# A change to a kernel

A Trainium2 kernel in raw Bass. Each change is traced through the code before it is run; then its result is given, and at the end why.

## The inputs

From the reference program:

~~~python
D_MODEL = 1024
BATCH = 1
SEQ = 256
DEPTH = 2
HEAD_DIM = 64
A_HEADS = 8
A_KV_HEADS = 2
A_WIDTH = A_HEADS * HEAD_DIM
A_KV_WIDTH = A_KV_HEADS * HEAD_DIM
IDX_HEADS = 4
IDX_DIM = 64
IDX_SCALE = (IDX_HEADS * IDX_DIM) ** -0.5
TOPK_MAX = 256
POOL_WINDOWS = (2, 4, 8, 16)
POOL_GROUP = 128
POOL_WIDTH = POOL_GROUP * len(POOL_WINDOWS)
EVEN_MIX_WIDTH = A_WIDTH + POOL_WIDTH
EVEN_IN_COLS = A_WIDTH + 2 * A_KV_WIDTH + IDX_HEADS * IDX_DIM + IDX_DIM + IDX_HEADS + POOL_WIDTH
C_HEADS = 16
C_WIDTH = C_HEADS * HEAD_DIM
D_FF = -(-8 * D_MODEL // (3 * 256)) * 256
N_EVEN = (DEPTH + 1) // 2
N_ODD = DEPTH // 2
Q_BLOCK = 128
EPS = 1e-6
DEPTH_2 = 1
RET_HEADS = 4
RET_DK = 128
RET_DV = 256
RET_CHUNK = 128
ROPE_BASE = 10000.0
MOBA_HEADS = 8
MOBA_DH = 64
MOBA_BLOCK = 256
MOBA_TOPK = 3
MOBA_QBLOCK = 64
FFN_HIDDEN = ((8 * D_MODEL + 3 * 256 - 1) // (3 * 256)) * 256
RET_QK = RET_HEADS * RET_DK
RET_V = RET_HEADS * RET_DV
MOBA_W = MOBA_HEADS * MOBA_DH
RMS_EPS = 1e-6
def setup_inputs(seed=0):
    out = dict(first_inputs(seed))
    for name, value in second_inputs(seed + 1).items():
        if name != "x":
            out[name + "_2"] = value
    return out
def setup_inputs(seed=0):
    import zlib
    import numpy as np
    out = dict(_drawn_inputs(seed))
    spreads = {}
    factors = {'ev_q_norm_g': 5.926,
     'ev_k_norm_g': 5.84,
     'norm1_w_2': 6.104,
     'q_norm_w_2': 8.0,
     'k_norm_w_2': 8.0,
     'norm2_w_2': 5.477}
    for name, (base, spread) in spreads.items():
        noise = np.random.default_rng([zlib.crc32(name.encode()), seed]).standard_normal(out[name].shape)
        drawn = base * np.exp(spread * noise) if base else spread * noise
        out[name] = __import__('jax').numpy.asarray(drawn.astype(out[name].dtype))
    for name, factor in factors.items():
        out[name] = (out[name] * factor).astype(out[name].dtype)
    return out
~~~

## The kernel

This version passes the check below. Parts that the changes do not touch are left out, as marked.

~~~python
from contextlib import ExitStack
import concourse.bass as bass
from concourse import mybir
import numpy as np
F32 = mybir.dt.float32
F32R = mybir.dt.float32r
ALU = mybir.AluOpType
ACT = mybir.ActivationFunctionType
AX_X = mybir.AxisListType.X
P = 128
SEQ = 256
NT = SEQ // P
D = 1024
KD = D // P
HD = 64
# ... lines 16 to 21 left out
IDX_HEADS = 4
IDX_SCALE = (IDX_HEADS * HD) ** -0.5
QK_SCALE = HD ** -0.5
RET_HEADS = 4
# ... lines 26 to 29 left out
TRI = P + SEQ
UNIT = 2048
RING = 3
SETS = SET_A, SET_B, SET_C = (0, 1), (2, 3), (4, 5)
# ... lines 34 to 39 left out
LAST_COLS, LAST_BANK = 256, 7
# ... lines 41 to 43 left out
def next_pair(p):
    return PAIRS[PAIRS.index(p) + 1]
def pair_before(p):
    return PAIRS[PAIRS.index(p) - 1]
# ... lines 48 to 67 left out
def constants():
# ... lines 69 to 80 left out
    src, dst = t[:, None], t[None, :]
    bands = []
    for w in (2, 4, 8, 16):
        full = np.where((dst >= src) & (dst - src < w), 1.0 / np.minimum(dst + 1, w), 0.0) - np.eye(SEQ)
# ... lines 85 to 88 left out
    for h in range(RET_HEADS):
        full = np.where(dst >= src, np.exp(np.maximum(dst - src, 0) * lg[h]), 0.0)
# ... lines 91 to 98 left out
def program(nc, x, norm_mix_g, norm_ffn_g, ev_w_in, ev_w_out, ev_q_norm_g, ev_k_norm_g, ev_pool_w,
# ... lines 100 to 119 left out
    KI_COLS = HD + IDX_HEADS
    ki, kvqi = (wide_src(w0, 1024, KI_COLS, k0) for k0 in (0, 4)), (wide_src(w0, 512, 512, k0) for k0 in (0, 4))
    FIRST_KVQI, U_KVQI = 1, 2
    units += [src for both in zip(ki, kvqi) for src in both]
    U_POOL = add_wide(w0, 1024 + KI_COLS)
# ... lines 125 to 127 left out
    U_QKV = [add_wide(od_w_qkv[0], 1024 * part + 512 * half)
             for part, half in ((0, 0), (1, 0), (0, 1), (1, 1), (2, 0), (2, 1))]
# ... lines 130 to 165 left out
    with ExitStack() as ctx:
# ... lines 167 to 171 left out
        high = sb("high", [P, RING, UNIT], F32R)
        low = sb("low", [P, RING, UNIT], F32R)
        xs = sb("xs", [P, NT, D])
        xn = sb("xn", [P, NT, D])
        xh = sb("xh", [P, KD, SEQ], F32R)
        xl = sb("xl", [P, KD, SEQ], F32R)
        mh = sb("mh", [P, KD, SEQ], F32R)
        ml = sb("ml", [P, KD, SEQ], F32R)
# ... lines 180 to 189 left out
        psum = ctx.enter_context(nc.psum_tensor("psum", [P, 8, 512], F32))
# ... lines 191 to 216 left out
        first_gain = sb("first_gain", [P, KD])
        gn_stats = sb("gn_stats", [P, NT, RET_HEADS, 6])
        FIRST_XT_BANKS = (4, 0, 1, 5, 6, 7, 2, 3)
        FIRST_GAIN_BANK = FIRST_XT_BANKS[KD - 1]
# ... lines 221 to 239 left out
        f_x = XT2.rearrange("p (k n) -> p k n", k=KD)
# ... lines 241 to 246 left out
        e_kw = take(SEQ)[0:KI_COLS, :]
# ... lines 248 to 287 left out
        m_x = arena[:, take.at:take.at + UNIT].rearrange("p (k n) -> p k n", k=KD)
# ... lines 289 to 301 left out
        first_xT, first_high, first_low = sem("first_xT"), sem("first_high"), sem("first_low")
        first_half_in = [sem(f"first_half_in{i}") for i in range(2)]
        first_half_high, first_half_low = sem("first_half_high"), sem("first_half_low")
        small_in = sem("small_in")
        landed = [sem(f"landed{i}") for i in range(RING)]
        high_ready, low_ready, unit_used = sem("high_ready"), sem("low_ready"), sem("unit_used")
# ... lines 308 to 356 left out
        def bank(b, c0=0, c1=512):
            return psum[:, b, c0:c1]
# ... lines 359 to 371 left out
        def first_xT_out(kk):
            return bank(FIRST_XT_BANKS[kk], 0, SEQ)
        HALVED = (FIRST_KVQI, U_KVQI + 1)
        def slot_tile(ring, n, k, cols):
            return ring[:, n % RING, k * cols:(k + 1) * cols]
# ... lines 377 to 391 left out
        def chunk_done(eng, unit, t):
            if t:
                eng.wait_ge(unit_used, unit + 2)
# ... lines 395 to 399 left out
        def step_done(eng, f, c, t):
            if t:
                eng.wait_ge(unit_used, U_FFN[f] + FFN_AT["U", c, 1] + 1)
            else:
                ss = step_set(c)
                before = sum(1 for u, s, _ in wide_chunks if s == ss and u < U_FFN[f])
                eng.wait_ge(wide_ready[ss], before + ((len(PLAIN) - 1) * f + PLAIN.index(c) if c else f + 1))
        def step_set(c):
            return 0 if c else 2
        def plain_seq(f, c):
            return len(PLAIN) * f + PLAIN.index(c)
        def down_seq(f, c):
            return FSTEPS * f + DOWN_SEQ[c]
        def pair_seq(f, p):
            return len(PAIRS) * f + PAIRS.index(p)
# ... lines 415 to 418 left out
        def sums_made(f, p, i):
            return len(DVE_SUMS) * pair_seq(f, p) + DVE_SUMS.index(i) + 1
        def p2_unit(j):
            return U_P2[0] + j + (3 if j >= 2 * P2_PAIR + 4 else 0)
        def b12_block(p):
            return XT1 if PAIRS.index(p) % 2 else X12
        def t1_block(p):
            return X12 if PAIRS.index(p) % 2 else XT1
# ... lines 427 to 430 left out
        def landed_count(n):
            m = RING_AT[n]
            return 32 * (m // RING + 1) - 16 * sum(1 for u in HALVED if u <= n and u % RING == m % RING)
# ... lines 434 to 453 left out
        def _(sp):
            def ring_slot_free(n):
                m = RING_AT[n]
                if m >= RING:
                    sp.wait_ge(low_ready, RING_UNITS[m - RING] + 1)
                return m % RING
            def load(n):
                r = ring_slot_free(n)
                for k0, cols, src in units[n]:
                    rows = src.shape[0] // P
                    dst = raw[:, r, k0 * cols:(k0 + rows) * cols].rearrange("p (k c) -> p k c", k=rows)
                    done = first_half_in[HALVED.index(n)] if n in HALVED and k0 == 0 else landed[r]
                    sp.dma_start(dst, src.rearrange("(k p) c -> p k c", p=P)).then_inc(done, 16)
            def up_quarter(f, dst, c, second, done):
                dst = dst.rearrange("p (k c) -> p k c", k=4)
                for j in range(2):
                    src = FFN_W[f][j][second * 4 * P:(second + 1) * 4 * P, c * FC:(c + 1) * FC]
                    sp.dma_start(dst[:, :, j * FC:(j + 1) * FC], src.rearrange("(k p) c -> p k c", p=P)).then_inc(done, 16)
            def load_up(f, c, second):
                r = ring_slot_free(U_FFN[f] + FFN_AT["U", c, second])
                up_quarter(f, raw[:, r, :], c, second, landed[r])
# ... lines 475 to 479 left out
            def load_ffn(f):
                n0 = U_FFN[f]
                p = FIRST_PAIR
                def low_is_made(*unit):
                    sp.wait_ge(low_ready, n0 + FFN_AT[unit] + 1)
# ... lines 485 to 500 left out
                sp.wait_ge(low_ready, ARENA_FREE[f])
# ... lines 502 to 549 left out
            while n < N_UNITS:
                if n in ga_block_read:
                    sp.wait_ge(ga_t_ready, ga_block_read[n])
                if n == U_GA[1]:
                    sp.wait_ge(logits_ready, 8)
                    dst = GA_X12.rearrange("p (k c) -> p k c", k=4)
                    for k0, cols, src in wide_src(W2, GA_COLS[1], 512, 0):
                        sp.dma_start(dst[:, k0:k0 + 2, :], src.rearrange("(k p) c -> p k c", p=P)).then_inc(ga_b12_in, 16)
                if not in_ring(n) and n in U_GA.values():
                    n += 1
                elif n in U_FFN:
                    load_ffn(U_FFN.index(n))
# ... lines 562 to 570 left out
        def _(pool):
# ... lines 572 to 602 left out
            def split_low(n):
                pool.wait_ge(high_ready, n + 1)
                pool.wait_ge(low_ready, n)
                nc.gpsimd.tensor_tensor(low[:, n % RING, :], raw[:, n % RING, :], high[:, n % RING, :].bitcast(F32), ALU.subtract
                                        ).then_inc(low_ready, 1)
# ... lines 608 to 637 left out
            dst = GA_X12.rearrange("p (k c) -> p k c", k=4)
            for k0, cols, src in wide_src(W2, GA_COLS[1], 512, 4):
                pool.dma_start(dst[:, k0:k0 + 2, :], src.rearrange("(k p) c -> p k c", p=P), accum_op=ALU.add).then_inc(ga_t3_in, 16)
# ... lines 641 to 650 left out
        def _(act):
            def split_high(n):
# ... lines 653 to 655 left out
                cols = sum(s.shape[0] // P * c for _, c, s in units[n]) if units[n] else UNIT
                act.wait_ge(landed[r], landed_count(n))
                if n >= RING:
                    act.wait_ge(unit_used, n - RING + 1)
                nc.scalar.activation(high[:, n % RING, 0:cols], raw[:, r, 0:cols], ACT.Copy).then_inc(high_ready, 1)
            def block_high(n, src):
                act.wait_ge(unit_used, n - RING + 1)
                nc.scalar.activation(high[:, n % RING, :], src, ACT.Copy).then_inc(high_ready, 1)
            def split_high_halves(n):
                i, r = HALVED.index(n), n % RING
                act.wait_ge(first_half_in[i], 16)
                if n >= RING:
                    act.wait_ge(unit_used, n - RING + 1)
                nc.scalar.activation(high[:, r, 0:UNIT // 2], raw[:, r, 0:UNIT // 2], ACT.Copy).then_inc(first_half_high, 1)
                act.wait_ge(landed[r], 32 * (n // RING + 1) - 16)
                nc.scalar.activation(high[:, r, UNIT // 2:], raw[:, r, UNIT // 2:], ACT.Copy).then_inc(high_ready, 1)
            def x_high(k, e, dst=xh, amid={}):
                for t in range(NT):
                    for q in range(2):
# ... lines 675 to 677 left out
                        nc.scalar.activation(dst[:, 4 * q:4 * q + 4, t * P:(t + 1) * P],
# ... lines 679 to 702 left out
            def headT_copy(event, dst, src, gain):
                act.wait_ge(headT_ready, event)
                nc.scalar.activation(dst, src, ACT.Copy, scale=gain).then_inc(headT_copied, 1)
            def copy_chunk(unit, t, dst, done, k, func=ACT.Copy):
                chunk_done(act, unit, t)
                scale = x_rstd(k, t)
                nc.scalar.activation(dst, bank(SETS[chunk_set(unit)][t]), func, scale=scale).then_inc(done, 1)
# ... lines 710 to 735 left out
            def ffn(f):
# ... lines 737 to 744 left out
                def hiddenT(c):
                    s = DOWN_SEQ[c]
                    act.wait_ge(hiddenT_ready, down_seq(f, c) + 1)
                    if s >= 2:
                        act.wait_ge(unit_used, n0 + FFN_AT["D", DOWNS[s - 2]] + 1)
                    nc.scalar.activation(gh[:, s % 2], bank(6).rearrange("p (k n) -> p k n", k=2), ACT.Copy).then_inc(gh_ready, 1)
                def up(c, second):
                    split_high(n0 + FFN_AT["U", c, second])
                def down(c):
                    split_high(n0 + FFN_AT["D", c])
                def pair_product_done(p, i):
                    act.wait_ge(unit_used, n0 + FFN_AT["P", p, i] + 1)
# ... lines 757 to 799 left out
                act.wait_ge(rstd_ready, 2 * NORMS.index(FFN_NORM[f]) + 2)
# ... lines 801 to 890 left out
            act.dma_start(gains[0:KD, 0:P], NORM_G[0].rearrange("(k p) -> k p", k=KD)).then_inc(first_gain_in, 16)
            def first_x_high(kk):
                act.wait_ge(first_xT, kk + 1)
                nc.scalar.activation(xh[:, kk, :], first_xT_out(kk), ACT.Copy, scale=first_gain[:, kk:kk + 1]
                                     ).then_inc(first_high, 1)
# ... lines 896 to 900 left out
            split_high_halves(FIRST_KVQI)
# ... lines 902 to 911 left out
            act.wait_ge(unit_used, 3)
            nc.scalar.activation(e_kw, psum[0:KI_COLS, KW_BANK, 0:SEQ], ACT.Copy).then_inc(kw_copied, 1)
            split_high(4)
            act.wait_ge(rstd_ready, 2)
            for t in range(NT):
                act.wait_ge(kw_ready, 1)
                kw = bank(KW_T_BANK, t * P, t * P + KI_COLS)
# ... lines 919 to 921 left out
                nc.scalar.activation(idx_w[:, t, :], kw[:, HD:KI_COLS], ACT.Copy, scale=x_rstd(0, t)
# ... lines 923 to 1030 left out
            def ga_done(i):
                act.wait_ge(unit_used, U_GA[i] + 1)
            def ga_gate(t, half, src, scale):
                nc.scalar.activation(gate_a[:, t, half * 512:(half + 1) * 512], src, ACT.Sigmoid, scale=scale).then_inc(gates_ready, 1)
            r0, r1 = x_rstd(4, 0), x_rstd(4, 1)
            for j in range(2 * len(U_P2)):
                c, last = divmod(j, 2)
                if j == 18:
                    ga_done(1)
                    act.wait_ge(low_ready, U_GA[5] + 1)
# ... lines 1041 to 1052 left out
                if j == 20:
# ... lines 1054 to 1056 left out
                    act.wait_ge(low_ready, U_GA[7] + 1)
# ... lines 1058 to 1074 left out
                if last:
# ... lines 1076 to 1087 left out
                    elif c >= 9:
                        half = c - 11
                        if half == 0:
                            act.wait_ge(rscore_ready, RET_HEADS)
                        for t in range(NT):
                            copy_chunk(unit, t, gate_b[:, t, half * 512:(half + 1) * 512], gates_ready, 4, ACT.Sigmoid)
# ... lines 1094 to 1121 left out
            for t in range(NT):
                for q in range(2):
                    act.wait_ge(retT_ready, 2 * t + q + 1)
                    nc.scalar.activation(xh[:, 4 * q:4 * q + 4, t * P:(t + 1) * P],
# ... lines 1126 to 1139 left out
        def _(dve):
            def split_low(n):
                if n >= N_UNITS:
                    return
                cols = sum(s.shape[0] // P * c for _, c, s in units[n]) if units[n] else UNIT
                dve.wait_ge(high_ready, n + 1)
                nc.vector.tensor_tensor(low[:, n % RING, 0:cols], raw[:, RING_AT[n] % RING, 0:cols],
                                        high[:, n % RING, 0:cols].bitcast(F32), ALU.subtract).then_inc(low_ready, 1)
            def block_low(n, src):
                dve.wait_ge(high_ready, n + 1)
                nc.vector.tensor_tensor(low[:, n % RING, :], src, high[:, n % RING, :].bitcast(F32), ALU.subtract
                                        ).then_inc(low_ready, 1)
            def split_low_halves(n):
                i, r = HALVED.index(n), n % RING
                dve.wait_ge(first_half_high, i + 1)
                nc.vector.tensor_tensor(low[:, r, 0:UNIT // 2], raw[:, r, 0:UNIT // 2], high[:, r, 0:UNIT // 2].bitcast(F32),
                                        ALU.subtract).then_inc(first_half_low, 1)
                dve.wait_ge(high_ready, n + 1)
                nc.vector.tensor_tensor(low[:, r, UNIT // 2:], raw[:, r, UNIT // 2:], high[:, r, UNIT // 2:].bitcast(F32),
                                        ALU.subtract).then_inc(low_ready, 1)
            def split_low_quarter(n, i):
                dve.wait_ge(high_ready, n + 1)
                c = slice(i * UNIT // 4, (i + 1) * UNIT // 4)
                ins = nc.vector.tensor_tensor(low[:, n % RING, c], raw[:, RING_AT[n] % RING, c], high[:, n % RING, c].bitcast(F32),
                                              ALU.subtract)
                if i == 3:
                    ins.then_inc(low_ready, 1)
            def half(h):
                return slice(h * 512, (h + 1) * 512)
            def x_low(k, t, q, hi=xh, lo=xl):
# ... lines 1170 to 1173 left out
            def x_parts(k, add, scale, hi=xh, lo=xl, amid={}):
# ... lines 1175 to 1186 left out
            def tall_done(unit, end, t, h):
                if t and h:
                    dve.wait_ge(unit_used, end)
                else:
                    dve.wait_ge(tall_part, 3 * (TALLS[unit] - 1) + 2 * t + h + 1)
            def residual(unit, end, banks):
                def add(t, h):
                    tall_done(unit, end, t, h)
                    nc.vector.tensor_tensor(xs[:, t, half(h)], bank(banks[2 * t + h]), xs[:, t, half(h)], ALU.add
                                            ).then_inc(x_added, 1)
                return add
            def gained(k, e):
                def scale(t, h):
                    dve.wait_ge(x_added, 4 * (e - 1) + 2 * t + h + 1)
                    dve.wait_ge(gains_in, 16 * e)
                    nc.vector.tensor_tensor(xn[:, t, half(h)], xs[:, t, half(h)], gains[:, half(h)], ALU.mult).then_inc(xn_ready, 1)
# ... lines 1203 to 1212 left out
            def head_scale(e, src, dst, heads, k):
                dve.wait_ge(head_rs_ready, e + 1)
                return nc.vector.scalar_tensor_tensor(out=dst, in0=src, scalar=x_rstd(k, e % 2), in1=heads, op0=ALU.mult, op1=ALU.mult)
# ... lines 1216 to 1249 left out
            def ffn(f):
                n0 = U_FFN[f]
                r0, r1 = x_rstd(FFN_NORM[f], 0), x_rstd(FFN_NORM[f], 1)
                def gated(c, t):
                    dve.wait_ge(silu_ready, 2 * plain_seq(f, c) + t + 1)
                    if c:
                        dve.wait_ge(hiddenT_ready, down_seq(f, PLAIN[PLAIN.index(c) - 1]) + 1)
# ... lines 1257 to 1264 left out
                def up(c, second):
                    split_low(n0 + FFN_AT["U", c, second])
# ... lines 1267 to 1271 left out
                def pair_product_done(p, i):
                    dve.wait_ge(unit_used, n0 + FFN_AT["P", p, i] + 1)
                def low_done(p, i):
                    dve.wait_ge(low_ready, n0 + FFN_AT["P", p, i] + 1)
# ... lines 1276 to 1293 left out
                def x_sums():
# ... lines 1295 to 1297 left out
                    nc.vector.tensor_tensor(f_x[:, :, 0:P], f_x[:, :, 0:P], bank(7, 0, P).unsqueeze(1).to_broadcast([P, KD, P]), ALU.mult
# ... lines 1299 to 1331 left out
                dve.wait_ge(rstd_ready, 2 * NORMS.index(FFN_NORM[f]) + 2)
# ... lines 1333 to 1441 left out
            def first_x_low(kk):
                dve.wait_ge(first_high, kk + 1)
                nc.vector.scalar_tensor_tensor(out=xl[:, kk, :], in0=first_xT_out(kk), scalar=first_gain[:, kk:kk + 1],
                                               in1=xh[:, kk, :].bitcast(F32), op0=ALU.mult, op1=ALU.subtract
                                               ).then_inc(first_low, 1)
            dve.wait_ge(first_gain_T, 1)
            nc.vector.tensor_copy(first_gain[:], bank(FIRST_GAIN_BANK, 0, KD)).then_inc(first_gain_ready, 1)
# ... lines 1449 to 1454 left out
            split_low_halves(FIRST_KVQI)
# ... lines 1456 to 1488 left out
            def topk_scores(t):
                cols, mask, score = topk(t)
# ... lines 1491 to 1494 left out
            def topk_rounds(t, rounds):
                cols, mask, score = topk(t)
# ... lines 1497 to 1499 left out
            def topk_mask(t):
                cols, mask, score = topk(t)
                hit = e_hit[:, 0:(t + 1) * P]
                step(nc.vector.tensor_scalar(hit, score, TAKEN, -MASKED, ALU.is_equal, ALU.mult))
                nc.vector.scalar_tensor_tensor(out=selbias[:, cols], in0=hit, scalar=MASKED, in1=mask, op0=ALU.add, op1=ALU.add
# ... lines 1505 to 1524 left out
            dve.wait_ge(low_ready, U_EOUT + 1)
# ... lines 1526 to 1578 left out
            def qk_scale(half, f):
                unit = U_QKV[2 * half + f]
                dst = (o_qT, o_kT)[f][:, half].rearrange("p (m j) t -> p m j t", m=2)
                dve.wait_ge(rbc_copied, 1)
                for m in range(2):
                    chunk_done(dve, unit, m)
                    nc.vector.tensor_tensor(dst[:, m], bank(SETS[chunk_set(unit)][m]).rearrange("p (j t) -> p j t", j=2),
# ... lines 1586 to 1610 left out
            def mx_sums():
                dve.wait_ge(mx_rbc, 1)
                dve.wait_ge(mx_copied, 4)
                nc.vector.tensor_tensor(m_x[:, :, 0:P], m_x[:, :, 0:P], bank(5, 0, P).unsqueeze(1).to_broadcast([P, KD, P]), ALU.mult
# ... lines 1615 to 1634 left out
            def ga_done(i):
                dve.wait_ge(unit_used, U_GA[i] + 1)
# ... lines 1637 to 1645 left out
            for j in range(2 * len(U_P2)):
                c, last = divmod(j, 2)
                if j == 18:
                    b21 = ga_raw(2)
                    dve.wait_ge(low_ready, U_GA[6] + 1)
# ... lines 1651 to 1699 left out
                if last and c in (3, 4):
# ... lines 1701 to 1703 left out
                    for t in range(NT):
                        chunk_done(dve, unit, t)
                        src = bank(SETS[s][t]).rearrange("p (h x d) -> p h x d", h=RET_HEADS, x=2)
                        dst = r_tok[:, t, c - 3, :].rearrange("p (h x d) -> p h x d", h=RET_HEADS, x=2)
# ... lines 1708 to 1711 left out
                        for x in range(2):
                            nc.vector.scalar_tensor_tensor(out=dst[:, :, x, :], in0=src[:, :, x, :], scalar=x_rstd(4, t), in1=spread(0, x),
# ... lines 1714 to 1744 left out
            for t in range(NT):
                for q in range(2):
                    dve.wait_ge(ret_high, 2 * t + q + 1)
                    s = (slice(None), slice(4 * q, 4 * q + 4), slice(t * P, (t + 1) * P))
                    nc.vector.tensor_tensor(xl[s], bank(2 + 2 * t + q).rearrange("p (k n) -> p k n", k=4),
                                            xh[s].bitcast(F32), ALU.subtract).then_inc(ret_low, 1)
# ... lines 1751 to 1753 left out
            for t in range(NT):
                for h in range(2):
                    tall_done(U_MOBA, U_RET, t, h)
                    nc.vector.tensor_tensor(gate_b[:, t, half(h)], bank(TALL_ENDS[2 * t + h]), gate_b[:, t, half(h)], ALU.mult
# ... lines 1758 to 1760 left out
            def gate(t, h):
                tall_done(U_RET, U_WO, t, h)
                nc.vector.tensor_tensor(gate_a[:, t, half(h)], bank(TALL_MID[2 * t + h]), gate_a[:, t, half(h)], ALU.mult
                                        ).then_inc(a_gated, 1)
            def mix(t, h):
# ... lines 1766 to 1768 left out
                nc.vector.tensor_tensor(xn[:, t, half(h)], gate_a[:, t, half(h)], gate_b[:, t, half(h)], ALU.add
# ... lines 1770 to 1776 left out
            first, second = xs[:, 1, 512:512 + LAST_COLS], xs[:, 1, 512 + LAST_COLS:D]
            dve.wait_ge(unit_used, U_FFN[2] + FFN_UNITS - 1)
            nc.vector.tensor_tensor(second, bank(TALL_MID[3], LAST_COLS, 512), second, ALU.add).then_inc(last_read, 1)
# ... lines 1780 to 1783 left out
            dve.wait_ge(unit_used, U_FFN[2] + FFN_UNITS)
            dve.wait_ge(last_read, 1)
            nc.vector.tensor_tensor(second, bank(LAST_BANK, 0, 512 - LAST_COLS), second, ALU.add).then_inc(x_added, 1)
        @block.tensor
        def _(pe):
            def three_products(out, n, k, cols, sh, sl, c0, c1, start, stop):
                wh, wl = slot_tile(high, n, k, cols)[:, c0:c1], slot_tile(low, n, k, cols)[:, c0:c1]
                nc.tensor.matmul(out, sh, wh, start=start, stop=False, skip_group_check=True)
                nc.tensor.matmul(out, sh, wl, start=False, stop=False, skip_group_check=True)
                return nc.tensor.matmul(out, sl, wh, start=False, stop=stop, skip_group_check=True)
            def with_high(out, n, k, cols, sh, sl, c0, c1, start):
                wh = slot_tile(high, n, k, cols)[:, c0:c1]
                nc.tensor.matmul(out, sh, wh, start=start, stop=False, skip_group_check=True)
                nc.tensor.matmul(out, sl, wh, start=False, stop=False, skip_group_check=True)
            def with_low(out, n, k, cols, sh, c0, c1, stop):
                return nc.tensor.matmul(out, sh, slot_tile(low, n, k, cols)[:, c0:c1], start=False, stop=stop, skip_group_check=True)
            def wait_x(k, t, q):
                pe.wait_ge(xl_ready, nth_low(k, t, q))
            def wide_unit(n, second, banks, cols, done, xk=None, mid=None, free=(), bank_free=None):
                halved = n in HALVED
                def x_tile(kk, t):
                    return slice(None), kk, slice(t * P, (t + 1) * P)
                def high_products(t):
                    for q, v in free:
                        pe.wait_ge(q, v - 1 + t)
                    if bank_free is not None:
                        pe.wait_ge(*bank_free[t])
                    if xk is not None:
                        wait_x(xk, t, second)
                    if t == 0:
                        if halved:
                            pe.wait_ge(first_half_high, HALVED.index(n) + 1)
                        else:
                            pe.wait_ge(high_ready, n + 1)
                    for k in range(4):
                        kk = 4 * second + k
                        if halved and t == 0 and k == 2:
                            pe.wait_ge(high_ready, n + 1)
                        s = x_tile(kk, t)
                        with_high(bank(banks[t], 0, cols), n, k, cols, xh[s], xl[s], 0, cols, kk == 0)
                    if mid and t == 0:
                        mid()
                def low_products(t):
                    if t == 0:
                        if halved:
                            pe.wait_ge(first_half_low, HALVED.index(n) + 1)
                        else:
                            pe.wait_ge(low_ready, n + 1)
                    for k in range(4):
                        kk = 4 * second + k
                        if halved and t == 0 and k == 2:
                            pe.wait_ge(low_ready, n + 1)
                        ins = with_low(bank(banks[t], 0, cols), n, k, cols, xh[x_tile(kk, t)], 0, cols, kk == KD - 1)
# ... lines 1837 to 1842 stand in the diff
                    high_products(1)
                else:
                    high_products(1)
                    low_products(0)
                low_products(1).then_inc(unit_used, 1)
            def wide(unit, second, cols=512, xk=None, mid=None):
                s = chunk_set(unit)
                wide_unit(FIRST_KVQI if unit + second == U_KVQI else unit + second, second, SETS[s], cols, wide_ready[s], xk=xk, mid=mid,
                          free=() if second else reads_before(unit))
            def tall_quarter(n, k0, t, k, start):
                s = (slice(None), k0 + k, slice(t * P, (t + 1) * P))
                for h in range(2):
                    ins = three_products(bank(TALL_MID[2 * t + h]), n, k, D, mh[s], ml[s], h * 512, (h + 1) * 512, start and k == 0, False)
                return ins
            def tall_unit(n, sh, sl, k0, banks, start, stop, mid=None, xk=None, late=None, last=False):
                if not stop:
                    order = [(t, k, h) for t in range(NT) for k in range(2) for h in range(2)]
                    pe.wait_ge(high_ready, n + 1)
                    for t, k, h in order:
                        if xk is not None and (k, h) == (0, 0):
                            wait_x(xk, t, k0 // 4)
                        s = (slice(None), k0 + k, slice(t * P, (t + 1) * P))
                        with_high(bank(banks[2 * t + h]), n, k, D, sh[s], sl[s], h * 512, (h + 1) * 512, start and k == 0)
                        if mid and (t, k, h) == (0, 1, 1):
                            mid()
                    pe.wait_ge(low_ready, n + 1)
                    for t, k, h in order:
                        s = (slice(None), k0 + k, slice(t * P, (t + 1) * P))
                        ins = with_low(bank(banks[2 * t + h]), n, k, D, sh[s], h * 512, (h + 1) * 512, False)
                    ins.then_inc(unit_used, 1)
                    return
                pe.wait_ge(low_ready, n + 1)
                order = [(k, h) for h in range(2) for k in range(2)]
                for t in range(NT):
                    if xk is not None:
                        wait_x(xk, t, k0 // 4)
                    if last and t:
                        for c0, c1 in ((0, 512), (512, 768), (768, D)):
                            for k in range(2):
                                s = (slice(None), k0 + k, slice(t * P, (t + 1) * P))
                                if c1 == D:
                                    ins = three_products(bank(LAST_BANK, 0, c1 - c0), n, k, D, sh[s], sl[s], c0, c1, k == 0, k == 1)
                                else:
                                    out = bank(banks[2 * t + c0 // 512], 0, c1 - c0)
                                    ins = three_products(out, n, k, D, sh[s], sl[s], c0, c1, False, k == 1)
                            if c1 < D:
                                ins.then_inc(tall_part, 1)
                            if not c0:
                                pe.wait_ge(last_read, 1)
                        break
                    for k, h in order:
                        s = (slice(None), k0 + k, slice(t * P, (t + 1) * P))
                        ins = three_products(bank(banks[2 * t + h]), n, k, D, sh[s], sl[s], h * 512, (h + 1) * 512,
# ... lines 1896 to 1902 left out
                ins.then_inc(unit_used, 1)
# ... lines 1904 to 1912 left out
            def softmax_logits(lb, qT, kT, masked):
                for t, (c0, c1) in ((1, (P, TRI)), (0, (0, P))):
                    for e in range(2):
                        rows = slice(e * HD, (e + 1) * HD)
                        ins = nc.tensor.matmul(bank(lb[e], c0, c1), qT[rows, t * P:(t + 1) * P], kT[rows, 0:c1 - c0], start=t == 1,
                                               stop=masked and t == 0, skip_group_check=True)
                return ins
            def add_selection(b):
                return nc.tensor.matmul(bank(b, 0, TRI), identr[:], selbias[:], start=False, stop=True, skip_group_check=True)
# ... lines 1922 to 1930 left out
            def softmax_pv(a, j, v):
                pe.wait_ge(probsT_copied, 8 * a + 2 * j + 2)
                for q, b, i in ((0, 0, 0), (1, 0, 1), (1, 1, 2)):
                    for e in range(2):
                        dst = pv_out(a, j, slice(e * HD, (e + 1) * HD))[:, q, :]
                        ins = nc.tensor.matmul(dst, v(b, e), probsT_of(a, j)[:, e, i * P:(i + 1) * P], start=i < 2, stop=i != 1,
                                               skip_group_check=True)
                ins.then_inc(pv_ready, 1)
            def ffn(f, xk, late=None):
# ... lines 1940 to 1956 left out
                def product(p, i, out, tile, start, stop):
                    n = n0 + FFN_AT["P", p, i]
                    pe.wait_ge(high_ready, n + 1)
                    for k in range(4):
                        with_high(out, n, k, 512, *tile(k), 0, 512, start and k == 0)
                    pe.wait_ge(low_ready, n + 1)
                    for k in range(4):
                        ins = with_low(out, n, k, 512, tile(k)[0], 0, 512, stop and k == 3)
                    ins.then_inc(unit_used, 1)
                def x_tile(t, q):
                    def tile(k):
                        s = (slice(None), 4 * q + k, slice(t * P, (t + 1) * P))
                        return xh[s], xl[s]
                    return tile
# ... lines 1971 to 1976 left out
                def x_row_scales():
                    pe.wait_ge(diag_ready, f + 1)
                    pe.wait_ge(x_copied, 4 * f + 4)
                    nc.tensor.matmul(bank(7, 0, P), f_ones, f_diag, start=True, stop=True,
                                     skip_group_check=True).then_inc(rbc_ready, 1)
                def product_1(p):
# ... lines 1983 to 1986 left out
                    product(p, 1, bank(0), x_tile(0, 0), True, False)
# ... lines 1988 to 1994 left out
                def products_6_2_3(p):
                    product(p, 6, bank(7), sum_tile(2), True, False)
                    pe.wait_ge(s1_ready, pairs_done(f, p))
                    product(p, 2, bank(0), x_tile(0, 1), False, True)
# ... lines 1999 to 2003 left out
                def product_4(p):
                    pe.wait_ge(c22_ready, pairs_done(f, p))
                    product(p, 4, bank(7), x_tile(1, 1), False, True)
# ... lines 2007 to 2024 left out
                    product_7(p)
                    wide_unit(n0 + FFN_AT["U", 6, 1], 1, SET_A, 512, wide_ready[0])
                    product_4(p)
                    hiddenT(p + 1)
                def third_pair(p):
                    product_1(p)
                    down(5)
                    hiddenT(4)
                    product_5(p)
                    down(4)
                    hiddenT(6)
                    products_6_2_3(p)
                    product_7(p)
                    down(6)
                    product_4(p)
                    hiddenT(p + 1)
                def last_pair(p):
                    product_1(p)
                    down(8)
                    hiddenT(7)
                    product_5(p)
                    products_6_2_3(p)
                    product_7(p)
                    down(7)
                    hiddenT(p + 1)
                    product_4(p)
                    down(p + 1, mid=lambda: hiddenT(p))
                    down(p, late=late)
                xT(xk, XT_BEFORE)
                wide_unit(n0, 0, SET_C, 512, wide_ready[2], xk=xk, mid=lambda: xT(xk, XT_MID))
                wide_unit(n0 + 1, 1, SET_C, 512, wide_ready[2], xk=xk)
                x_row_scales()
                wide_unit(n0 + 2, 0, SET_A, 512, wide_ready[0])
                hiddenT(0)
                wide_unit(n0 + 3, 1, SET_A, 512, wide_ready[0])
                down(0)
                first_pair(FIRST_PAIR)
                second_pair(SECOND_PAIR)
                third_pair(THIRD_PAIR)
                last_pair(LAST_PAIR)
            def first_x_T(t, q):
                pe.wait_ge(x_in[t][q], 16)
                if (t, q) == FIRST_ORDER[1]:
                    pe.wait_ge(first_gain_ready, 1)
                for j in range(4):
                    kk = 4 * q + j
                    ins = nc.tensor.transpose(first_xT_out(kk)[:, t * P:(t + 1) * P], xs[:, t, kk * P:(kk + 1) * P], ident)
                    if t:
                        ins.then_inc(first_xT, 1)
            pe.wait_ge(ident_in, 16)
            pe.wait_ge(first_gain_in, 16)
            nc.tensor.transpose(bank(FIRST_GAIN_BANK, 0, KD), gains[0:KD, 0:P], ident[0:KD, 0:KD]).then_inc(first_gain_T, 1)
            for t, q in FIRST_ORDER:
# ... lines 2078 to 2092 stand in the diff
                for t in range(NT):
                    ins = nc.tensor.transpose(bank(KW_T_BANK, t * P, t * P + KI_COLS), e_kw[:, t * P:(t + 1) * P],
                                              ident[0:KI_COLS, 0:KI_COLS])
                ins.then_inc(kw_ready, 1)
            index_unit(0)
            wide(U_KVQI, 0)
            index_unit(1)
            wide(U_KVQI, 1, mid=index_kw)
            def index_T():
                pe.wait_ge(ki_copied, 2)
                pe.wait_ge(idx_w_copied, 2)
                transposes(4, [e_kk[:, t, :] for t in range(NT)], kiT_ready)
                pe.wait_ge(vqi_copied, 2)
                transposes(5, [e_vqi[:, t, P + j * P:P + (j + 1) * P] for j in range(2) for t in range(NT)], qiT_ready)
            def index_scores():
                pe.wait_ge(kiT_copied, 1)
                pe.wait_ge(qiT_copied, 1)
                for t in range(NT):
                    k = (t + 1) * P
                    for h in range(IDX_HEADS):
                        rows = slice((h % 2) * HD, (h % 2 + 1) * HD)
                        ins = nc.tensor.matmul(bank(4 + 2 * t + h % 2, (h // 2) * k, (h // 2 + 1) * k),
                                               e_qiT[rows, h // 2, t * P:(t + 1) * P], e_kiT[rows, 0:k], start=True, stop=True,
                                               skip_group_check=True)
                    ins.then_inc(idx_ready, 1)
            def pooling():
                pe.wait_ge(u_copied, 2)
                pe.wait_ge(rel_ready, 1)
                pe.wait_ge(bands_in, 16)
                for g in range(4):
                    dst = bank(4 + g // 2, (g % 2) * SEQ, (g % 2 + 1) * SEQ)
                    c = slice(g * P, (g + 1) * P)
                    nc.tensor.matmul(dst, e_u[:, 0, c], bands[:, g, 0:SEQ], start=True, stop=False, skip_group_check=True)
                    ins = nc.tensor.matmul(dst[:, P:SEQ], e_u[:, 1, c], bands[:, g, SEQ:TRI], start=False, stop=True,
                                           skip_group_check=True)
                ins.then_inc(pooled_ready, 1)
            def pool_mix():
                pe.wait_ge(pooled_copied, 1)
                pe.wait_ge(headT_copied, 1)
                pe.wait_ge(poolw_scaled, 1)
                for g in range(4):
                    ins = nc.tensor.matmul(bank(6 + g // 2, (g % 2) * SEQ, (g % 2 + 1) * SEQ), poolw[:, g, :], e_pm[:, g, :],
                                           start=True, stop=True, skip_group_check=True)
                ins.then_inc(poolmix_ready, 1)
            def even_qT():
                for t in range(NT):
                    pe.wait_ge(head_normed, 3 + t)
                    transposes(6 + t, [e_qn[:, t, j * P:(j + 1) * P] for j in range(4)], headT_ready)
            def even_kT():
                pe.wait_ge(head_normed, 2)
                pe.wait_ge(rel_ready, 2)
                transposes(6, [e_kn[:, t, g * P:(g + 1) * P] for g in range(2) for t in range(NT)], headT_ready)
# ... lines 2145 to 2163 left out
            pe.wait_ge(low_ready, E0 + 1)
# ... lines 2165 to 2168 left out
            tall_quarter(E0, 4, 1, 1, True).then_inc(unit_used, 1)
# ... lines 2170 to 2173 left out
            pe.wait_ge(low_ready, E1 + 1)
# ... lines 2175 to 2182 left out
            tall_quarter(E1, 6, 1, 1, False).then_inc(unit_used, 1)
# ... lines 2184 to 2186 left out
            pe.wait_ge(low_ready, E2 + 1)
# ... lines 2188 to 2193 left out
            tall_quarter(E2, 0, 1, 1, False).then_inc(unit_used, 1)
# ... lines 2195 to 2202 left out
            def norm_rows():
                pe.wait_ge(rdiag_ready, 1 + NT)
                for t in range(NT):
                    ins = nc.tensor.matmul(bank(RBC_BANK, t * P, (t + 1) * P), o_ones, o_diag[:, t, :], start=True, stop=True,
                                           skip_group_check=True)
                ins.then_inc(rbc_made, 1)
            def turned_unit(unit, second, mid):
                n, s = unit + second, chunk_set(unit)
                free = () if second else reads_before(unit)
                def out(m, b):
                    return bank(SETS[s][m], b * SEQ, (b + 1) * SEQ)
                def cols(m, b):
                    return slice((2 * m + b) * P, (2 * m + b + 1) * P)
                def high_products(m):
                    for q, v in free:
                        pe.wait_ge(q, v - 1 + m)
                    if m == 0:
                        pe.wait_ge(high_ready, n + 1)
                    for k in range(4):
                        kk = 4 * second + k
                        for b in range(2):
                            wh = slot_tile(high, n, k, 512)[:, cols(m, b)]
                            nc.tensor.matmul(out(m, b), wh, xh[:, kk, :], start=kk == 0 and b == 0, stop=False, skip_group_check=True)
                            nc.tensor.matmul(out(m, b), wh, xl[:, kk, :], start=False, stop=False, skip_group_check=True)
                    if m == 0:
                        mid()
                def low_products(m):
                    if m == 0:
                        pe.wait_ge(low_ready, n + 1)
                    for k in range(4):
                        kk = 4 * second + k
                        for b in range(2):
                            ins = nc.tensor.matmul(out(m, b), slot_tile(low, n, k, 512)[:, cols(m, b)], xh[:, kk, :], start=False,
                                                   stop=kk == KD - 1, skip_group_check=True)
                    if second and m == 0:
                        ins.then_inc(wide_ready[s], 1)
                    return ins
                high_products(0)
                if second:
                    low_products(0)
                    high_products(1)
                else:
                    high_products(1)
                    low_products(0)
                low_products(1).then_inc(unit_used, 1)
            def stick_z(p):
                half, j = divmod(p, 4)
                for t, (c0, c1) in enumerate(((P, TRI), (0, P))):
                    for e in range(2):
                        rows = slice(e * HD, (e + 1) * HD)
                        q, k = o_qT[rows, half, j, (1 - t) * P:(2 - t) * P], o_kT[rows, half, j, 0:c1 - c0]
                        ins = nc.tensor.matmul(bank(z_bank(p) + e, c0, c1), q, k, start=t == 0, stop=t == 1, skip_group_check=True)
# ... lines 2255 to 2280 left out
            def stick_pv(p, u):
                half, j = divmod(p, 4)
# ... lines 2283 to 2287 left out
                pe.wait_ge(v_copied, 2 * half + 2)
                for e in range(2):
                    a = o_aT[:, p % A_RING, e, :]
                    v = [o_v[:, half, b, (2 * j + e) * HD:(2 * j + e + 1) * HD] for b in range(NT)]
                    dst = [psum[e * HD:(e + 1) * HD, pv_bank(p) + t, TRI:512] for t in range(NT)]
                    nc.tensor.matmul(dst[0], v[0], a[:, 0:P], start=True, stop=True, skip_group_check=True)
                    nc.tensor.matmul(dst[1], v[0], a[:, P:SEQ], start=True, stop=False, skip_group_check=True)
                    ins = nc.tensor.matmul(dst[1], v[1], a[:, SEQ:TRI], start=False, stop=True, skip_group_check=True)
# ... lines 2296 to 2329 left out
            def ga_product(i, out, sh, sl, start, stop):
                n = U_GA[i]
                pe.wait_ge(high_ready, n + 1)
                for k in range(4):
                    with_high(bank(out), n, k, 512, sh[:, k, :], sl[:, k, :], 0, 512, start and k == 0)
                pe.wait_ge(low_ready, n + 1)
                for k in range(4):
                    ins = with_low(bank(out), n, k, 512, sh[:, k, :], 0, 512, stop and k == 3)
                ins.then_inc(unit_used, 1)
            def ga_x(t, q):
                s = (slice(None), slice(4 * q, 4 * q + 4), slice(t * P, (t + 1) * P))
                return xh[s], xl[s]
# ... lines 2342 to 2367 left out
            for j in range(2 * len(U_P2)):
                c, second = divmod(j, 2)
# ... lines 2370 to 2376 left out
                elif c > P2_PAIR:
                    banks = SETS[c % 2]
                    wide_unit(p2_unit(j), second, banks, 512, wide_ready[c % 2], bank_free=None if second else GA_FREED[c - P2_PAIR - 2])
                else:
                    wide(U_P2[c], second, xk=4 if j < 2 else None, mid=mid)
                if j == 1:
                    pe.wait_ge(mx_diag, 1)
                    pe.wait_ge(mx_copied, 4)
                    nc.tensor.matmul(bank(5, 0, P), m_ones, m_diag, start=True, stop=True, skip_group_check=True).then_inc(mx_rbc, 1)
# ... lines 2386 to 2405 left out
                if j == 18:
                    pe.wait_ge(ropeT_copied, 4)
                    for h in range(RET_HEADS):
                        nc.tensor.matmul(bank(4 + h, 0, SEQ), r_kT[:, h, 0:P], r_qT[:, h, :], start=True, stop=True, skip_group_check=True)
                        nc.tensor.matmul(bank(4 + h, SEQ, TRI), r_kT[:, h, P:SEQ], r_qT[:, h, P:SEQ], start=True, stop=True,
                                         skip_group_check=True).then_inc(rscore_ready, 1)
                if j == 20:
                    pe.wait_ge(rv_copied, 4)
                    for h in range(RET_HEADS):
                        pe.wait_ge(decayed, h + 1)
                        v = [r_v[:, b, h * RET_DV:(h + 1) * RET_DV] for b in range(NT)]
                        nc.tensor.matmul(bank(4 + h, 0, RET_DV), r_a[:, h, 0:P], v[0], start=True, stop=True, skip_group_check=True)
                        nc.tensor.matmul(bank(4 + h, RET_DV, 512), r_a[:, h, P:SEQ], v[0], start=True, stop=False, skip_group_check=True)
                        nc.tensor.matmul(bank(4 + h, RET_DV, 512), r_a[:, h, SEQ:TRI], v[1], start=False, stop=True,
                                         skip_group_check=True).then_inc(ro_ready, 1)
# ... lines 2421 to 2432 left out
            for p in range(4):
                tall_unit(U_RET + p, xh, xl, 2 * p, TALL_MID, p == 0, p == 3, late=mix_late)
# ... lines 2435 to 2459 left out
~~~

## The check

Each version is built for the chip and then run in the instruction-level simulator with its race detector on. The run must end, and the outputs must be finite and agree with the reference within bounds. A version can fail by a data race, a semaphore race, a deadlock, NaN or inf, wrong values, a read of memory that it has not written, or a refusal by the build. The simulator fills memory that was never written with NaN and refuses most reads of bytes that still belong to an earlier tile.

## Change 1, to the kernel above

~~~diff
--- before.py
+++ after.py
@@ -1837,6 +1837,18 @@
                     if second and t == 0:
                         ins.then_inc(done, 1)
                     return ins
+                def first_unit_high():
+                    for half in range(2):
+                        pe.wait_ge(*((high_ready, n + 1) if half else (first_half_high, HALVED.index(n) + 1)))
+                        for t in range(2):
+                            for k in (2 * half, 2 * half + 1):
+                                s = x_tile(k, t)
+                                with_high(bank(banks[t], 0, cols), n, k, cols, xh[s], xl[s], 0, cols, k == 0)
+                if n == FIRST_KVQI:
+                    first_unit_high()
+                    low_products(0)
+                    low_products(1).then_inc(unit_used, 1)
+                    return
                 high_products(0)
                 if second:
                     low_products(0)
@@ -2078,15 +2090,19 @@
                 first_x_T(t, q)
             def index_unit(second):
                 n = 2 * second
-                pe.wait_ge(low_ready, n + 1)
                 dst = psum[0:KI_COLS, KW_BANK, 0:SEQ]
+                pe.wait_ge(high_ready, n + 1)
                 for k in range(4):
                     kk = 4 * second + k
-                    wh, wl = slot_tile(high, n, k, KI_COLS), slot_tile(low, n, k, KI_COLS)
+                    pe.wait_ge(first_high, kk + 1)
+                    nc.tensor.matmul(dst, slot_tile(high, n, k, KI_COLS), xh[:, kk, :], start=kk == 0, stop=False, skip_group_check=True)
+                pe.wait_ge(low_ready, n + 1)
+                for k in range(4):
+                    kk = 4 * second + k
+                    nc.tensor.matmul(dst, slot_tile(low, n, k, KI_COLS), xh[:, kk, :], start=False, stop=False, skip_group_check=True)
                     pe.wait_ge(first_low, kk + 1)
-                    nc.tensor.matmul(dst, wh, xh[:, kk, :], start=kk == 0, stop=False, skip_group_check=True)
-                    nc.tensor.matmul(dst, wl, xh[:, kk, :], start=False, stop=False, skip_group_check=True)
-                    ins = nc.tensor.matmul(dst, wh, xl[:, kk, :], start=False, stop=kk == KD - 1, skip_group_check=True)
+                    ins = nc.tensor.matmul(dst, slot_tile(high, n, k, KI_COLS), xl[:, kk, :], start=False, stop=kk == KD - 1,
+                                           skip_group_check=True)
                 ins.then_inc(unit_used, 1)
             def index_kw():
                 pe.wait_ge(kw_copied, 1)
~~~

### Trace

1. The hunks in order.
- Hunk 1, `wide_unit`: adds `first_unit_high()` and a branch for `n == FIRST_KVQI` (n = 1). It touches `banks[0]`, `banks[1]`, `xh`, `xl`, `high` slot 1, and the waits on `first_half_high` and `high_ready`.
- Hunk 2, `index_unit(second)`, n = 0 then 2: the one loop of three products per k becomes a high loop and a second loop. The high loop's waits are now `high_ready` before it and `first_high` inside it, ahead of each matmul. `low_ready` moves between the loops and `first_low` moves into the second loop. It touches `psum[0:KI_COLS, KW_BANK, 0:SEQ]`, `xh`, `xl`, and `high`/`low` slots 0 and 2.

2. Hunk 1, which call takes the branch. `units += [src for both in zip(ki, kvqi) for src in both]` gives unit 0 = ki first half, 1 = kvqi first half, 2 = ki second half, 3 = kvqi second half. `wide(U_KVQI, 0)` has unit + second = 2 = `U_KVQI`, so n = 1 and second = 0. `wide(U_KVQI, 1)` gives n = 3 and keeps the old path. The branch is therefore taken once, with kk = k, which matches `x_tile(k, t)`.

3. Hunk 1, loops by hand.
- Half 0: wait `first_half_high` >= 1 (`HALVED.index(1)` = 0), then t = 0 with k = 0, 1 and t = 1 with k = 0, 1. `start` is true only for k = 0, once per bank.
- Half 1: wait `high_ready` >= 2, then k = 2, 3 for both t.
- `split_high_halves` writes columns 0:1024 before `first_half_high` and columns 1024:2048 before `high_ready`. With cols = 512, k = 0, 1 lie in the first half and k = 2, 3 in the second.
- `low_products(0)` waits `first_half_low` >= 1 and, at k = 2, `low_ready` >= 2. `low_products(1)` follows on the same queue and adds 1 to `unit_used`.

Each output gets 4 x 2 high products and 4 low products, and no stop, since kk reaches only 3. The sums and the increment count are unchanged.

4. Does a `first_mm` in the new order wipe the other tile's partial sums? t = 0 and t = 1 use two different banks, and the Trainium skill's page on PSUM states that a starting matmul clears bits only in its own bank's quadrants. Closed by `bank(banks[t], 0, cols)`.

5. Hunk 1 drops `for q, v in free: pe.wait_ge(q, v - 1 + t)` for this unit. Is a needed wait lost? `reads_before` is left out, so its content for the first wide chunk cannot be read. What earlier waits cover is visible: by the time `index_unit(0)` ends, PE has waited `first_low` >= 4. The DVE and ACT reads of the xT tiles for kk = 0..3 are then finished, in banks 4, 0, 1 and 5. If the chunk's set is A or C, its banks are free. The set is in unseen lines, so no finding is drawn here.

6. Do `xh` and `xl` exist for unit 1? `first_low` >= 4 was waited in the second loop of `index_unit(0)`, and each `first_x_low(kk)` itself waits `first_high` >= kk + 1. Both arrays are written for kk 0..3 across all 256 columns. Closed.

7. Hunk 2, operands. Trip n = 0: `high_ready` >= 1 covers unit 0's `high`. `first_high` >= kk + 1 covers `xh[:, kk, :]`. `low_ready` >= 1 covers `low`, and `first_low` >= kk + 1 covers `xl[:, kk, :]` just before it is read. Trip n = 2: `high_ready` >= 3, `first_high` 5..8, `low_ready` >= 3, `first_low` 5..8. The inputs are all written before they are read, and `start` occurs once, at kk = 0. The final matmul carries stop at kk = 7. Deadlock: these units have n < RING = 3, so neither their high nor low splits wait on `unit_used` in the printed functions. No cycle shows.

8. Hunk 2, the output. Does the first matmul of `index_unit(0)` write a bank that something still reads? `first_xT_out(kk)` returns `bank(FIRST_XT_BANKS[kk], 0, SEQ)` with banks (4, 0, 1, 5, 6, 7, 2, 3). All eight banks hold an xT tile in columns 0:256 over all 128 partitions. The definition of `KW_BANK` is left out, but whichever of the eight it is, columns 0:256 of partitions 0:68 overlap an xT tile.

Each such tile has two readers: ACT in `first_x_high(kk)` (`activation(xh[:, kk, :], first_xT_out(kk), ...)`) and DVE in `first_x_low(kk)` (`in0=first_xT_out(kk)`).

9. What the removed position of the wait protected. Before the change, PE waited `low_ready` >= 1 and `first_low` >= 1 ahead of the `start=True` matmul. For bank 4 (kk = 0), `first_low` >= 1 means DVE has finished with that tile, and ACT too, because DVE waited `first_high` >= 1. For banks 0, 1 or 5, only the hidden DVE order behind `low_ready` could have served. In either case the guard came from a DVE increment.

10. What remains before the first write now: `high_ready` >= 1 and `first_high` >= 1. Both are ACT increments: `split_high(0)` waits only `landed[r]` among its printed waits, and `first_x_high(0)` waits only `first_xT` >= 1. Does any earlier PE wait come from DVE after an xT read? In `first_x_T` PE waits `x_in` and `first_gain_ready`; the latter is incremented by the `tensor_copy` of the gain, and the print places no xT read before it. `ident_in` and `first_gain_in` are DMA counts. None is incremented by `first_x_low`.

11. Following the best case, `KW_BANK` = 4. ACT finishes `first_x_high(0)` and `first_high` becomes 1. That single value releases DVE's `first_x_low(0)`, which reads bank 4 columns 0:256, and satisfies PE's `pe.wait_ge(first_high, kk + 1)` at kk = 0. If unit 0's high part is ready, PE's `start=True` matmul overwrites bank 4 while DVE reads it for `xl[:, 0, :]`. Nothing orders the two. PE waits for `first_low` >= 1 only in the second loop, four matmuls later. With `KW_BANK` at another bank the DVE read is even later, so the gap is no smaller.

12. Could `high_ready` arrive late enough on some hidden chain through DVE? ACT lines 896 to 900 are left out, so a wait there on `first_low` is not excluded, but nothing printed suggests one: the high parts are made for DVE to subtract from, and the flow goes ACT to DVE. Being late in time would not count as an order anyway. The Trainium skill's page on PSUM states that a TensorE write and a VectorE read in one bank and quadrant at the same time raise a collision, so the pair is a fault in itself besides the overwritten data.

13. The remaining place, `index_unit(1)`: it accumulates into `KW_BANK` without a start, after all of the first unit, and DVE has by then passed `first_low` >= 4. No new access there is worse.

14. Weighing. Hunk 1's order and counts hold as far as they can be seen, with `free` unresolved. Hunk 2 leaves the first write of `KW_BANK` unordered against DVE's `first_x_low` read of the xT tile in that bank. This does not depend on timing for a detector that follows semaphores, and it precedes any check of values. The forecast is a data race in PSUM, at the first matmul of `index_unit(0)`; the doubt left is the few hidden ACT lines.

Verdict before the run: it fails with a data race (chance of passing: 8 in 100).

### Result

The version failed with a data race.

~~~text
PsumBankConflict: PSUM bank conflict (core 0): PE WRITE(psum) and the earlier DVE READ(psum) both use PSUM bank 4, partitions 0-31, and nothing orders them: the earlier instruction is DVE instruction #2 and engine PE is only synchronized with DVE instructions through #1.
Prior Instruction I-2124 : DVE TensorScalarPtr wait:S[first_high]>=1 out=[dt.float32r@xl_set:[[2048, 128], [1, 256]]] in=[dt.float32@psum_set+2048:[[4096, 128], [1, 256]], dt.float32@first_gain_set:[[8, 128], [1, 1]], dt.float32@xh_set:[[2048, 128], [1, 256]]] op0=AluOpType.mult reverse0=False op1=AluOpType.subtract reverse1=False apply_transpose=False is_tensor_scalar_addr=False is_scalar_tensor_tensor=True is_tensor_tensor_scan=False negate_second_output=False  update:S[first_low]++1
Current Instruction I-3853 :  PE Matmult wait:S[first_high]>=1 out=[dt.float32@psum_set+2048:[[4096, 68], [1, 256]]] in=[dt.float32r@xh_set:[[2048, 128], [1, 256]], dt.float32r@high_set:[[6144, 128], [1, 68]]] start_tensor_calc=True stop_tensor_calc=False tile_size=(128, 128) tile_position=(0, 0) 
~~~

## Trying a fix

Steps 9 to 11 found this: DVE #2, `first_x_low(0)`, reads bank 4 while PE waits only for `first_high` >= 1. A repair can supply `first_low` >= 1 before the first write. Step 5's dropped `free` waits are likely the same slip, so they return too.

~~~diff
--- before.py
+++ after.py
@@ -1839,4 +1839,7 @@
                     return ins
                 def first_unit_high():
+                    for t in range(NT):
+                        for q, v in free:
+                            pe.wait_ge(q, v - 1 + t)
                     for half in range(2):
                         pe.wait_ge(*((high_ready, n + 1) if half else (first_half_high, HALVED.index(n) + 1)))
@@ -2092,4 +2095,5 @@
                 n = 2 * second
                 dst = psum[0:KI_COLS, KW_BANK, 0:SEQ]
+                pe.wait_ge(first_low, 1)
                 pe.wait_ge(high_ready, n + 1)
                 for k in range(4):
~~~

`first_low` reaches 1 when DVE finishes its read of bank 4, and that read itself follows ACT's, so both readers precede the first write. DVE needs only `first_high` for it, so no cycle appears. The `free` waits stood before the same unit's products before the change, with no PE increment between them, so they add no deadlock. Counts and sums stay. The left-out lines leave a small risk of a second race. Chance of passing: 91 in 100.

The patched version passed the check.

The run confirms that the patch cures the reported race; the patched version was not run on a chip. The `free` waits rest on a guess at the left-out `reads_before`. Given up is the overlap of the first index matmul with `first_x_low(0)`. For `second` = 1 the new `first_low` wait is redundant and could be limited to the first unit.

## Why change 1 failed

Before the change, `pe.wait_ge(first_low, kk + 1)` stood ahead of the first matmul and so also protected DVE's read of the bank that this matmul overwrites.

The rule comes from the message and the Trainium skill's PSUM page: a TensorE write and a VectorE read in one bank and quadrant at the same time collide, with an error and wrong data.

The trace in hindsight. Steps 9 to 11 decided it. The result settles `KW_BANK` as 4 and shows that the left-out ACT lines of step 12 gave no order.

Step 5 is false in part: "If the chunk's set is A or C, its banks are free". Set C is (4, 5), and bank 4 holds the index sum, which the second index unit still adds to, so of the two only set A would be free. The step rested on left-out lines for the set and for `reads_before`. The patched version puts the `free` loop back.

To carry over. When products are reordered so that a matmul no longer waits for the operand another engine derives from PSUM, check whether that wait also protected the engine's read of the bank the first matmul overwrites.
